# A change to a kernel

A Trainium2 kernel in raw Bass. Each change is traced through the code before it is run; then its result is given, and at the end why.

## The inputs

From the reference program:

~~~python
D_MODEL = 1024
BATCH = 1
SEQ = 2048
DEPTH = 1
N_META = 16
EXPAND = 2
D_MIX = EXPAND * D_MODEL
POOL_WINDOWS = (2, 4, 8, 16)
N_POOL_GROUPS = len(POOL_WINDOWS)
D_POOL = D_MIX // 4
POOL_GROUP = D_POOL // N_POOL_GROUPS
MAX_WINDOW = max(POOL_WINDOWS)
D_SSM = D_MIX - D_POOL
SSM_HEAD_DIM = 64
N_SSM_HEADS = D_SSM // SSM_HEAD_DIM
N_SSM_GROUPS = 4
HEADS_PER_GROUP = N_SSM_HEADS // N_SSM_GROUPS
D_STATE = 128
CONV_WIDTH = 4
CHUNK = 128
D_XBC = D_SSM + 2 * N_SSM_GROUPS * D_STATE
D_IN_PROJ = D_POOL + D_SSM + D_XBC + N_SSM_HEADS
META_PAD = (-N_META) % CHUNK
D_FF = 4 * D_MODEL
EPS = 1e-5
kernel_name = "hymba_pool_ssd_hybrid"
_drawn_inputs = setup_inputs
def setup_inputs(seed: int = 0) -> dict:
    key = jax.random.key(seed)
    ks = jax.random.split(key, 20)
    f32 = jnp.float32
    nrm = lambda k, shape, s: jax.random.normal(k, shape, f32) * s
    dt0 = jnp.exp(jax.random.uniform(ks[8], (DEPTH, N_SSM_HEADS), f32, np.log(1e-3), np.log(1e-1)))
    return {
        "x": nrm(ks[0], (BATCH, SEQ, D_MODEL), 1.0),
        "meta": nrm(ks[1], (N_META, D_MODEL), 1.0),
        "norm_mix_w": 1.0 + nrm(ks[2], (DEPTH, D_MODEL), 0.05),
        "w_in": nrm(ks[3], (DEPTH, D_MODEL, D_IN_PROJ), D_MODEL ** -0.5),
        "pool_w": nrm(ks[4], (DEPTH, N_POOL_GROUPS, POOL_GROUP, POOL_GROUP), POOL_GROUP ** -0.5),
        "pool_scale": 1.0 + nrm(ks[5], (DEPTH, D_POOL), 0.1),
        "conv_w": nrm(ks[6], (DEPTH, CONV_WIDTH, D_XBC), CONV_WIDTH ** -0.5),
        "conv_b": nrm(ks[7], (DEPTH, D_XBC), 0.02),
        "dt_bias": dt0 + jnp.log(-jnp.expm1(-dt0)),
        "a_log": jnp.log(jax.random.uniform(ks[9], (DEPTH, N_SSM_HEADS), f32, 1.0, 16.0)),
        "d_skip": 1.0 + nrm(ks[10], (DEPTH, N_SSM_HEADS), 0.1),
        "ssm_norm_w": 1.0 + nrm(ks[11], (DEPTH, D_SSM), 0.05),
        "w_out": nrm(ks[12], (DEPTH, D_MIX, D_MODEL), D_MIX ** -0.5),
        "norm_ffn_w": 1.0 + nrm(ks[13], (DEPTH, D_MODEL), 0.05),
        "w_ff1": nrm(ks[14], (DEPTH, D_MODEL, D_FF), D_MODEL ** -0.5),
        "w_ff2": nrm(ks[15], (DEPTH, D_FF, D_MODEL), D_FF ** -0.5),
        "norm_f_w": 1.0 + nrm(ks[16], (D_MODEL,), 0.05),
    }
def setup_inputs(seed=0):
    import zlib
    import numpy as np
    out = dict(_drawn_inputs(seed))
    spreads = {}
    factors = {'meta': 2.752, 'conv_b': 2.846}
    for name, (base, spread) in spreads.items():
        noise = np.random.default_rng([zlib.crc32(name.encode()), seed]).standard_normal(out[name].shape)
        drawn = base * np.exp(spread * noise) if base else spread * noise
        out[name] = __import__('jax').numpy.asarray(drawn.astype(out[name].dtype))
    for name, factor in factors.items():
        out[name] = (out[name] * factor).astype(out[name].dtype)
    return out
~~~

## The kernel

This version passes the check below. Parts that the changes do not touch are left out, as marked.

~~~python
from contextlib import ExitStack
import concourse.bass as bass
from concourse import mybir
P = 128
D_MODEL, SEQ, N_META = 1024, 2048, 16
D_POOL, D_SSM, HEAD = 512, 1536, 64
GROUPS, HEADS_PER_GROUP = 4, 6
HEADS = GROUPS * HEADS_PER_GROUP
GW = HEADS_PER_GROUP * HEAD
D_FF = 4096
EPS = 1e-5
FAR = -1e30
# ... lines 13 to 18 left out
CH = TB // P
KT = D_MODEL // P
CONV_TILES = (D_SSM + 2 * GROUPS * P) // P
STEPS = GROUPS * CH
# ... lines 23 to 25 left out
UNITS = U_OUT + 16
# ... lines 27 to 54 left out
    def __init__(self, sem, per_block, start=1, first=None):
        self.sem, self.per_block, self.start = sem, per_block, start
        self.first = per_block if first is None else first
    def wait(self, eng, b, n):
        assert self.start + n >= 1
        done = self.first + (b - 1) * self.per_block if b else 0
        eng.wait_ge(self.sem, done + (self.start + n))
class Steps:
    def __init__(self, eng, sem):
        self.eng, self.sem, self.n = eng, sem, 0
    def mark(self, ins):
        self.n += 1
        ins.then_inc(self.sem, 1)
        return self.n
    def wait(self, n):
        self.eng.wait_ge(self.sem, n)
    def link(self, ins):
        self.wait(self.mark(ins))
# ... lines 73 to 93 left out
    return sum(conv_tile(m) is not None for m in range(unit_of(b, v) + 1))
# ... lines 95 to 106 left out
def build(nc, x, meta, norm_mix_w, w_in, pool_w, pool_scale, conv_w, conv_b, dt_bias, a_log,
          d_skip, ssm_norm_w, w_out, norm_ffn_w, w_ff1, w_ff2, norm_f_w, out):
    ctx = ExitStack()
    with ctx:
# ... lines 111 to 144 left out
        xw = sb("xw", [P, GW])
# ... lines 146 to 149 left out
        S = sb("S", [P, GROUPS, GW])
        hist = sb("hist", [P, CONV_TILES, 3])
        phist = sb("phist", [P, 4, 16])
        tri = sb("tri", [P, P])
# ... lines 154 to 183 left out
        s_both = at("s_both", [P, 2, GW], h_at, F32R)
        xw_both = at("xw_both", [P, 2, GW], h_at + 3072, F32R)
# ... lines 186 to 217 left out
        bank = [ctx.enter_context(nc.psum_tensor(f"bank{i}", [P, 512], F32)) for i in range(4)]
# ... lines 219 to 274 left out
        zc_ps = sig("zc_ps", STEPS)
        xb_ready = sig("xb_ready", STEPS)
        exp_ready = sig("exp_ready", STEPS)
        zs_ready = sig("zs_ready", STEPS)
        xw_ready = sig("xw_ready", STEPS)
        g_ready = sig("g_ready", STEPS)
        cs_split_hi = sig("cs_split_hi", 2 * STEPS, 1, 0)
        s_split_lo = sig("s_split_lo", STEPS, 1, 0)
        xw_split_hi = sig("xw_split_hi", STEPS, 1, 0)
# ... lines 284 to 289 left out
        gated = sig("gated", STEPS)
        state_ready = sig("state_ready", STEPS)
# ... lines 292 to 322 left out
        dve_sem, pool_sem, act_sem = sem("dve_step"), sem("pool_step"), sem("act_step")
# ... lines 324 to 359 left out
        def softplus_rest(steps, rows, n, chunks, part=None):
# ... lines 361 to 428 left out
        def low_part(pool, N):
            if N >= UNITS:
                return
            pool.wait_ge(w_hi_ready, N + 1)
            nc.gpsimd.tensor_tensor(w_lo[:, N % 2, :], raw[:, N % RING, :],
                                    w_hi[:, N % 2, :].bitcast(F32), ALU.subtract
                                    ).then_inc(w_lo_ready, 1)
# ... lines 436 to 516 left out
        def mixer_plan(b):
            per_group = ITEMS_G if b else UNITS_G
            for g in range(1, GROUPS + 1):
                for c in range(CH):
                    n = g * per_group + 2 * c
                    n1, n2 = (n, (n + 1,)) if g < GROUPS else (None, (pool_item(b) + c,))
                    if b and g < GROUPS and c == CH - 1:
                        n2 = (n + 1, n + 2)
                    yield (g - 1) * CH + c, g - 1, c, n1, n2
        def z_part(c):
            return F[:, F_Z + c * GW:F_Z + (c + 1) * GW]
        with nc.Block() as block:
            @block.sync
            def _(sp):
# ... lines 531 to 564 left out
                initial = [s for s in signals if s.start and s not in (state_ready, up_out, *sums_loaded)]
# ... lines 566 to 624 left out
                                 w_ff1[0, :, c:c + 2 * P].rearrange("(k p) c -> p k c", p=P)
                                 ).then_inc(pair_loaded[p % 2], 16)
                for b in range(BLOCKS):
# ... lines 628 to 636 stand in the diff
                        g, j = divmod(n, UNITS_G)
                        if g >= 2 or g == 1 and j >= 5:
                            after = {5: 0, 7: 1, (0 if b else 1): 2, 3: 3}.get(j)
                            done = g if j >= 5 else g - 1
                            if after is not None and 0 < done < GROUPS:
# ... lines 642 to 645 left out
                    for d in range(2):
                        for i, kp in enumerate(OUT_ORDER):
                            load(N0 + U_OUT + d * 8 + i,
# ... lines 649 to 659 left out
                            if b == LAST and (d, i) == (0, 6):
                                yT_ps.wait(sp, b, STEPS)
                                up_out.wait(sp, b, ups(b))
                                state_ready.wait(sp, b, STEPS)
# ... lines 664 to 666 left out
                    if b < LAST:
                        for n in range(RING - 2):
                            load(N0 + UNITS + n, in_unit(n))
# ... lines 670 to 676 left out
                    if b < LAST:
                        for n in (RING - 2, RING - 1):
                            load(N0 + UNITS + n, in_unit(n))
# ... lines 680 to 828 left out
            def _(pool):
# ... lines 830 to 837 left out
                pool.affine_select(out=tri[:, :], in_=ones[:, :], compare_op=ALU.is_ge,
# ... lines 839 to 852 left out
                low_part(pool, 0)
                low_part(pool, 1)
                steps = Steps(pool, pool_sem)
                def inverse_root(b, dst, src, sums, nsum, count, n_out):
                    sums.wait(pool, b, nsum)
                    steps.link(nc.gpsimd.tensor_tensor(src, src, eps[:, 0:n_out], ALU.add))
# ... lines 859 to 879 left out
                for b in range(BLOCKS):
                    N0 = b * UNITS
                    for n in range(UNITS_G):
                        if b and n == 0:
                            inverse_root(b - 1, r2[:, :], ssf[:, :], h_sumsq, CH, h_rstd, CH)
                        low_part(pool, N0 + n + 2)
                    for q, g, c, n1, n2 in mixer_plan(b):
                        if b == 0 and n1 is not None:
                            low_part(pool, N0 + n1 + 2)
                        if b:
                            cs_split_hi.wait(pool, b, 2 * q + 1)
# ... lines 891 to 893 left out
                            cs_split_hi.wait(pool, b, 2 * q + 2)
                            nc.gpsimd.tensor_tensor(s_both[:, 1, :], S[:, g, :],
                                                    s_both[:, 0, :].bitcast(F32), ALU.subtract
# ... lines 897 to 901 left out
                        steps.link(nc.gpsimd.tensor_tensor(by_head(ty[:, :]), by_head(xb[:, :]),
                                                           per_head(dsk, 0, g), ALU.mult))
                        def carry():
                            nc.gpsimd.tensor_tensor(by_head(S[:, g, :]), by_head(S[:, g, :]),
                                                    per_head(cd, c, g), ALU.mult
                                                    ).then_inc(scd_ready.sem, 1)
                        gains_ready.wait(pool, b, 1)
# ... lines 909 to 920 stand in the diff
                    inverse_root(b, rsy[:, :], ssy[:, :], ssy_ready, STEPS, rsy_ready, 1)
                    for d in range(2):
                        for u in range(8):
                            low_part(pool, N0 + U_OUT + d * 8 + u + 2)
# ... lines 925 to 928 left out
                def left_sum(p, name):
                    a11, a12, a21, a22 = [left_quarter(p, x) for x in ("11", "12", "21", "22")]
                    s1, s2, s34 = w_sum
                    if name == "s1":
# ... lines 933 to 935 left out
                        ins = nc.gpsimd.tensor_tensor(s1[:, :, :], a21, a22, ALU.add)
                    if name == "s2":
# ... lines 938 to 940 left out
                        ins = nc.gpsimd.tensor_tensor(s2[:, :, :], s1[:, :, :], a11, ALU.subtract)
                    if name == "s3":
# ... lines 943 to 946 left out
                        ins = nc.gpsimd.tensor_tensor(s34[:, :, :], a11, a21, ALU.subtract)
                    if name == "s4":
                        pool.wait_ge(w1_sum, 4 * p + 2)
                        pool.wait_ge(w1_lo_dve, lows_before(7 * p + 4, "dve"))
                        ins = nc.gpsimd.tensor_tensor(s34[:, :, :], a12, s2[:, :, :], ALU.subtract)
# ... lines 952 to 992 left out
                def second_sum(c, name):
# ... lines 994 to 1005 left out
                    elif name != "t3":
# ... lines 1007 to 1023 left out
                for n in range(len(final_tiles)):
                    i = slice(n, n + 1)
                    pool.wait_ge(f_sumsq, n + 1)
                    steps.link(nc.gpsimd.tensor_tensor(f_stat[:, 0, i], f_stat[:, 0, i],
# ... lines 1028 to 1031 left out
            def _(act):
# ... lines 1033 to 1037 left out
                nc.scalar.activation(m_n, m_in, ACT.Copy, scale=rstd[0:16, 1:2]
# ... lines 1039 to 1052 left out
                for t in (0, 2):
                    nc.scalar.activation(h[:, t, :], h[:, t, :], ACT.Copy, scale=r2[:, t:t + 1]
                                         ).then_inc(p_xn, 1)
                for k in range(KT):
                    act.wait_ge(p_ps, k + 1)
                    nc.scalar.activation(hnT_hi[:, k, :], bank[k % 2][:, :], ACT.Copy,
# ... lines 1059 to 1068 left out
                def evac(b, v):
# ... lines 1070 to 1073 left out
                    if piece:
# ... lines 1075 to 1079 left out
                        nc.scalar.activation(pre[:, s, 0:GW], ps[:, 0:GW], ACT.Tanh, scale=0.5)
                        nc.scalar.activation(acc[:, s, 0:GW], ps[:, 0:GW], ACT.Copy, scale=0.5
# ... lines 1082 to 1086 left out
                    if ct is not None:
                        w3 = par[:, W_CONV + 60 + ct:W_CONV + 61 + ct]
                        hist_read = steps.mark(nc.scalar.activation(
                            pre[:, s, 0:3], hist[:, ct, :], ACT.Copy))
# ... lines 1091 to 1093 left out
                        nc.scalar.activation(hist[:, ct, :], ps[:, TB - 3:TB], ACT.Copy)
                        nc.scalar.activation(pre[:, s, 3:3 + TB], ps, ACT.Copy
                                             ).then_inc(up_evac.sem, 1)
                    elif n < U_POOL:
                        nc.scalar.activation(pre[:, s, 0:TB], ps, ACT.Tanh, scale=0.5)
                        nc.scalar.activation(acc[:, s, 0:TB], ps, ACT.Copy, scale=0.5
                                             ).then_inc(up_evac.sem, 1)
                    else:
                        i = n - U_POOL
                        hist_read = steps.mark(nc.scalar.activation(
                            pre[:, s, 0:16], phist[:, i, :], ACT.Copy))
                        nc.scalar.activation(pre[:, s, 16:16 + TB], ps, ACT.Copy)
                        steps.wait(hist_read)
                        nc.scalar.activation(phist[:, i, :], ps[:, TB - 16:TB], ACT.Copy
                                             ).then_inc(up_evac.sem, 1)
                def tanh(b, v):
                    if v is None or item_conv(b, v) is None:
# ... lines 1111 to 1114 left out
                def norm_tile(b, k):
                    hn_ps.wait(act, b, k + 1)
                    nc.scalar.activation(hnT_hi[:, k, :], bank[2 + k % 2][:, :], ACT.Copy,
                                         scale=par[:, W_NMIX + k:W_NMIX + k + 1]
                                         ).then_inc(hn_hi.sem, 1)
                def h_tile(b, k, dst, src):
                    hT_ps.wait(act, b, k + 1)
                    nc.scalar.activation(dst, src, ACT.Copy,
# ... lines 1123 to 1131 left out
                def h_scale(b, t):
                    h_rstd.wait(act, b, 1)
                    h_stored.wait(act, b, 16 * CH)
                    nc.scalar.activation(h[:, t, :], h[:, t, :], ACT.Copy, scale=r2[:, t:t + 1]
                                         ).then_inc(h_scaled.sem, 1)
                def right_high(i):
# ... lines 1138 to 1146 left out
                    for s in range(2):
                        k = slice(2 * s, 2 * s + 2)
                        nc.scalar.activation(hi[:, k, :], src[:, k, :], ACT.Copy).then_inc(b_hi, 1)
                def y_high(b, q):
                    g, c = divmod(q, CH)
                    yT_ps.wait(act, b, q + 1)
                    if b and q == 0:
                        hT_stored.wait(act, b - 1, 16)
# ... lines 1155 to 1160 stand in the diff
                                         ).then_inc(yn_ready.sem, 1)
                def y_squares(b, q):
                    gated.wait(act, b, q + 1)
                    rsy_ready.wait(act, b, q)
                    yn_ready.wait(act, b, q)
                    nc.scalar.activation(yo[:, :], y[:, :], ACT.Square, scale=GW ** -0.5,
# ... lines 1167 to 1176 left out
                for b in range(BLOCKS):
                    N0 = b * UNITS
                    dtT_ps.wait(act, b, 1)
                    nc.scalar.activation(win_tmp[0:2 * HEADS, 0:TB], bank[2][0:2 * HEADS, :], ACT.Copy
# ... lines 1181 to 1184 left out
                    for n in range(ITEMS_G if b else UNITS_G):
                        if b == 0:
                            high_part(act, N0 + n + 2)
                        evac(b, n)
                        if b == 0 and n == 4:
                            act.wait_ge(c_pe, PW_TURNED)
                            for i in range(4):
                                last = nc.scalar.activation(pw[:, i, :], bank[3][:, i * P:(i + 1) * P],
                                                            ACT.Copy,
# ... lines 1194 to 1197 left out
                            nv_ready.wait(act, b, 1)
                            nc.scalar.activation(ev[:, :], nv[:, :], ACT.Exp
                                                 ).then_inc(ev_ready.sem, 1)
# ... lines 1201 to 1207 stand in the diff
                            nc.scalar.activation(dte[:, :], dte[:, :], ACT.Exp
                                                 ).then_inc(gains_ready.sem, 1)
                            acsT_ps.wait(act, b, 1)
                            nc.scalar.activation(acsT, bank[3][0:HEADS, :], ACT.Copy
                                                 ).then_inc(acsT_ready.sem, 1)
                    pending = None
                    for q, g, c, n1, n2 in mixer_plan(b):
                        if n1 is not None:
                            if b == 0:
                                high_part(act, N0 + n1 + 2)
                            evac(b, n1)
                            tanh(b, pending)
                        if b:
                            yoff_ps.wait(act, b, q)
                            nc.scalar.activation(c_both[:, 0, :],
                                                 group_tile(g, 1)[:, c * P:(c + 1) * P],
                                                 ACT.Copy).then_inc(cs_split_hi.sem, 1)
                        sums_loaded[c].wait(act, b, 16 * (g + 1))
                        ydiag_ps.wait(act, b, q)
                        for r in range(HEADS_PER_GROUP):
                            o = c * HEADS + g * HEADS_PER_GROUP + r
# ... lines 1229 to 1238 stand in the diff
                        xb_ps.wait(act, b, q + 1)
                        ty_ready.wait(act, b, q)
                        xw_ready.wait(act, b, q)
                        if b == 0:
                            state_ps.wait(act, b, q - 1 if q else 0)
                        nc.scalar.activation(b_both[q % 2][:, 0, :] if b else b_plain[:, q % 2, :],
# ... lines 1245 to 1250 stand in the diff
                            nc.scalar.activation(zs[:, :], bank[3][:, 0:GW], ACT.Copy
                                                 ).then_inc(zs_ready.sem, 1)
                        if q:
                            y_squares(b, q - 1)
# ... lines 1255 to 1266 stand in the diff
                            evac(b, n)
                        pending = n2[-1]
                    y_squares(b, STEPS - 1)
                    y_high(b, STEPS - 2)
                    for d in range(2):
                        for u in range(8):
                            high_part(act, N0 + U_OUT + d * 8 + u + 2)
                            if d == 0 and u == 0:
                                y_norm(b, STEPS - 1)
                            if d == 0 and u < 2:
                                for i in (2 * u, 2 * u + 1):
                                    up_out.wait(act, b, pool_item(b) + i + 1)
                                    nc.scalar.activation(T_hi[:, i, :], F[:, i * TB:(i + 1) * TB],
                                                         ACT.Copy).then_inc(pool_hi.sem, 1)
# ... lines 1281 to 1289 left out
                            if d == 0 and u in (5, 6):
                                rstd_ready.wait(act, b, 1)
                                for t in (2 * (u - 5), 2 * (u - 5) + 1):
                                    nc.scalar.activation(xn[:, t, :], xn[:, t, :], ACT.Copy,
# ... lines 1294 to 1302 left out
                def left_high(g):
# ... lines 1304 to 1316 left out
                    nc.scalar.activation(hi, left_source(g), ACT.Copy).then_inc(w1_hi, 1)
                def relu_square(n):
# ... lines 1319 to 1333 left out
                    if pos is None:
# ... lines 1335 to 1341 left out
                def refill_high(r):
# ... lines 1343 to 1346 left out
                    for s in range(2):
                        k = slice(2 * s, 2 * s + 2)
                        nc.scalar.activation(hi[:, k, :], refill[i % 3][:, k, :], ACT.Copy
                                             ).then_inc(refill_hi, 1)
                def bg_highs(j, n):
                    act.wait_ge(bg_sum, 4 * (j + 1))
                    act.wait_ge(bg_stored, 16 * (7 * j + 1))
                    nc.scalar.activation(bg_high[n], h[:, n + 1, :], ACT.Copy
                                         ).then_inc(bg_hi, 1)
                def second_high(q):
# ... lines 1357 to 1366 left out
                    elif q == 1:
# ... lines 1368 to 1371 left out
                    for s in range(2):
                        k = slice(2 * s, 2 * s + 2)
                        nc.scalar.activation(hi[:, k, :], src[:, k, :], ACT.Copy).then_inc(w2_hi, 1)
                def t_high(x):
# ... lines 1376 to 1383 left out
                    for s in range(2):
                        k = slice(2 * s, 2 * s + 2)
                        nc.scalar.activation(hi[:, k, :], t_raw[x % 2][:, k, :], ACT.Copy
# ... lines 1387 to 1397 left out
                for g in range(PRODS):
# ... lines 1399 to 1403 left out
                    elif 3 <= g < 5:
                        h_scale(LAST, 2 * g - 6)
                        h_scale(LAST, 2 * g - 5)
                    elif 6 <= g < 10:
# ... lines 1408 to 1412 left out
                    if n is not None:
# ... lines 1414 to 1437 left out
            def _(pe):
# ... lines 1439 to 1535 left out
                def z_unit(b, s, g, c):
# ... lines 1537 to 1541 left out
                    for k in range(KT):
                        for j, (t, w) in enumerate(((hnT_hi, whi), (hnT_hi, wlo), (hnT_lo, whi))):
                            mm = nc.tensor.matmul(
                                bank[s][:, 0:GW].rearrange("p (u c) -> p u c", c=P),
# ... lines 1546 to 1580 left out
                def slot1(b, q, g, c):
# ... lines 1582 to 1585 left out
                    if c == 0:
                        up_out.wait(pe, b, g * (ITEMS_G if b else UNITS_G) + 5)
                        if b == 0 and q == 0:
                            state_ready.wait(pe, b, 0)
# ... lines 1590 to 1595 left out
                    if b == 0:
                        zs_ready.wait(pe, b, q)
# ... lines 1598 to 1602 left out
                    nc.tensor.matmul(bank[3][:, GW:GW + P], group_tile(g, 0)[:, cols],
                                     group_tile(g, 1)[:, cols], start=True, stop=True
                                     ).then_inc(zc_ps.sem, 1)
                def y_offset(b, q, g, c):
                    if b == 0:
                        state_ready.wait(pe, b, q)
                        nc.tensor.matmul(bank[7][:, 0:GW], group_tile(g, 1)[:, c * P:(c + 1) * P],
                                         S[:, g, :], start=True, stop=True).then_inc(yoff_ps.sem, 1)
                        return
                    s_split_lo.wait(pe, b, q + 1)
                    for j, (i, o) in enumerate(((0, 0), (0, 1), (1, 0))):
                        mm = nc.tensor.matmul(bank[7][:, 0:GW], c_both[:, i, :], s_both[:, o, :],
# ... lines 1615 to 1623 left out
                def diagonal(b, q):
                    g_ready.wait(pe, b, q + 1)
                    xw_ready.wait(pe, b, q + 1)
# ... lines 1627 to 1636 left out
                def state(b, q):
                    yo_ready.wait(pe, b, q + 1)
                    if b == 0:
                        xw_ready.wait(pe, b, q + 1)
                        nc.tensor.matmul(bank[7][:, 0:GW], b_plain[:, q % 2, :], xw[:, :],
# ... lines 1642 to 1644 left out
                    for j, (i, o) in enumerate(((0, 0), (0, 1), (1, 0))):
                        mm = nc.tensor.matmul(bank[7][:, 0:GW], b_both[q % 2][:, i, :],
                                              xw_both[:, o, :], start=(j == 0), stop=(j == 2))
                    mm.then_inc(state_ps.sem, 1)
                def running_totals(b):
                    dA_ready.wait(pe, b, 1)
                    nc.tensor.matmul(bank[2][:, 128:128 + NB], tri[:, :], dA[:, :],
# ... lines 1652 to 1654 left out
                for b in range(BLOCKS):
# ... lines 1656 to 1665 left out
                    for n in range(ITEMS_G if b else UNITS_G):
# ... lines 1667 to 1678 left out
                        if b == 0 and n in (1, 2):
# ... lines 1680 to 1682 left out
                            for g in (2 * n - 2, 2 * n - 1):
                                nc.tensor.matmul(bank[4 + g][:, 0:GW],
                                                 m_tok[:, D_SSM + g * P:D_SSM + (g + 1) * P],
                                                 m_xw[:, g * GW:(g + 1) * GW], start=True,
# ... lines 1687 to 1693 left out
                        if b and 1 <= n < 5:
                            for k in (2 * n - 2, 2 * n - 1):
                                if k == 0:
                                    dtT_ready.wait(pe, b, 1)
                                elif k == 1:
                                    nv_ready.wait(pe, b, 1)
# ... lines 1700 to 1710 stand in the diff
                            else:
                                pe.wait_ge(c_act, PW_SCALED)
                            for c in range(CH):
# ... lines 1714 to 1717 left out
                    for q, g, c, n1, n2 in mixer_plan(b):
                        if n1 is not None:
                            unit(b, n1)
# ... lines 1721 to 1727 left out
                        for n in n2:
# ... lines 1729 to 1744 left out
                    def after_mixer(t):
                        if t == 0:
                            xb_ready.wait(pe, b, STEPS)
                        elif t == 2:
                            gated.wait(pe, b, STEPS)
                        elif t == 3:
                            state_ready.wait(pe, b, STEPS)
# ... lines 1752 to 1772 left out
                def bank_free(p, m):
                    if m == 1 and p >= 2:
                        pe.wait_ge(relu_done, 4 * (p - 2) + 1)
                    elif m in (6, 5, 4) and p >= 2:
                        pe.wait_ge(c_op, 6 * (p - 2) + {6: 3, 5: 6, 4: 5}[m])
                    elif m in (2, 7, 3):
                        pe.wait_ge(c_op, 6 * p + {2: 1, 7: 2, 3: 4}[m])
                    elif p == 0 and m in (1, 6):
                        up_evac.wait(pe, LAST, ups(LAST))
                    elif p == 1 and m in (1, 6):
                        down_add.wait(pe, LAST, CH + 1 + BANK1[m])
                    elif p == 1:
# ... lines 1785 to 1841 left out
            def _(dve):
# ... lines 1843 to 1846 left out
                nc.vector.tensor_scalar(par[:, 0:100], bank[1][:, 0:100], 0.5, None, ALU.mult)
# ... lines 1848 to 1850 left out
                nc.vector.tensor_tensor(
                    m_hT, bank[2][:, 0:128].rearrange("p (k t) -> p k t", t=16),
                    par[:, W_NMIX:W_NMIX + KT].unsqueeze(2).to_broadcast([P, KT, 16]),
                    ALU.mult).then_inc(c_vec, 1)
# ... lines 1855 to 1858 left out
                steps.link(nc.vector.tensor_copy(wdt_hi, wdt[:, :, :]))
                steps.link(nc.vector.tensor_tensor(wdt_lo, wdt[:, :, :],
# ... lines 1861 to 1876 left out
                for k in range(KT):
                    dve.wait_ge(p_hi, k + 1)
                    nc.vector.scalar_tensor_tensor(
                        hnT_lo[:, k, :], bank[k % 2][:, :],
                        par[:, W_NMIX + k:W_NMIX + k + 1], hnT_hi[:, k, :].bitcast(F32),
                        ALU.mult, ALU.subtract).then_inc(p_lo, 1)
# ... lines 1883 to 1905 left out
                steps.link(nc.vector.tensor_tensor(dtw[0:16, 0:HEADS], dtt[0:16, 0:HEADS],
                                                   dte[0:16, 0:HEADS], ALU.mult))
# ... lines 1908 to 1914 left out
                nc.vector.tensor_tensor(
                    by_head(m_xw), by_head(m_tok[:, 0:D_SSM]),
                    dtw[0:16, 0:HEADS].unsqueeze(2).to_broadcast([16, HEADS, HEAD]), ALU.mult
# ... lines 1918 to 1922 left out
                def meta_states(n):
# ... lines 1924 to 1926 left out
                    for g in (2 * n - 4, 2 * n - 3):
                        dve.wait_ge(c_pe, 6 + g)
                        carried = nc.vector.tensor_copy(S[:, g, :], bank[4 + g][:, 0:GW])
                    if n == 3:
                        carried.then_inc(state_ready.sem, state_ready.start)
                def taps(b, n):
                    ct = None if n is None else item_conv(b, n)
                    if ct is None:
# ... lines 1935 to 1937 left out
                    for k in (2, 1, 0):
                        w = par[:, W_CONV + 20 * k + ct:W_CONV + 20 * k + ct + 1]
                        ins = nc.vector.scalar_tensor_tensor(
                            acc[:, s, 0:TB], pre[:, s, k:k + TB], w, acc[:, s, 0:TB],
                            ALU.mult, ALU.add)
                        if k:
                            steps.link(ins)
                    ins.then_inc(tap_ready.sem, 1)
                def finish(b, v):
                    if v is None:
                        return
                    s = v % 2
                    if piece_of(b, v):
                        g, c = piece_of(b, v)
                        up_evac.wait(dve, b, v + 1)
                        gated.wait(dve, b, (g - 1) * CH + c + 1 if g else 0)
                        nc.vector.scalar_tensor_tensor(z_part(c), pre[:, s, 0:GW], 1.0,
                                                       acc[:, s, 0:GW], ALU.add, ALU.mult
                                                       ).then_inc(up_out.sem, 1)
                        return
                    n = unit_of(b, v)
                    ct = conv_tile(n)
                    if n < U_POOL:
                        if ct is not None:
                            th_ready.wait(dve, b, convs_upto(b, v))
                        else:
                            up_evac.wait(dve, b, v + 1)
                        g, j = divmod(n, UNITS_G)
                        if n >= UNITS_G and j == 0:
                            state_ps.wait(dve, b, (g - 1) * CH if g >= 2 else 0)
                        nc.vector.scalar_tensor_tensor(group_tile(g, j), pre[:, s, 0:TB], 1.0,
                                                       acc[:, s, 0:TB], ALU.add, ALU.mult
                                                       ).then_inc(up_out.sem, 1)
                        return
                    i = n - U_POOL
                    up_evac.wait(dve, b, v + 1)
                    E_ = TB + 16
                    res = F[:, i * TB:(i + 1) * TB]
                    cur, first = pre[:, s, :], 0
                    bufs = [acc[:, s, :], win_tmp[:, :], acc[:, s, :]]
                    for lev in range(i + 1):
                        sh = 1 << lev
                        lo = first + sh
                        if lev == i:
                            steps.link(nc.vector.tensor_tensor(res, cur[:, 16:E_],
                                                               cur[:, 16 - sh:E_ - sh], ALU.add))
                        else:
                            dst = bufs[lev]
                            steps.link(nc.vector.tensor_tensor(dst[:, lo:E_], cur[:, lo:E_],
                                                               cur[:, first:E_ - sh], ALU.add))
                            cur, first = dst, lo
                    nc.vector.scalar_tensor_tensor(res, res, 1.0 / (2 << i), pre[:, s, 16:E_],
                                                   ALU.mult, ALU.subtract
                                                   ).then_inc(up_out.sem, 1)
                def norm_low(b, k):
                    hn_hi.wait(dve, b, k + 1)
                    nc.vector.scalar_tensor_tensor(
                        hnT_lo[:, k, :], bank[2 + k % 2][:, :],
                        par[:, W_NMIX + k:W_NMIX + k + 1], hnT_hi[:, k, :].bitcast(F32),
                        ALU.mult, ALU.subtract).then_inc(hn_lo.sem, 1)
                def y_finish(b, q):
# ... lines 1999 to 2002 left out
                    if b == 0:
                        zs_ready.wait(dve, b, q + 1)
# ... lines 2005 to 2009 left out
                    steps.link(nc.vector.tensor_tensor(y[:, :], bank[6][:, 0:GW], ty[:, :],
                                                       ALU.add))
                    nc.vector.tensor_tensor(y[:, :], y[:, :], gate, ALU.mult
                                            ).then_inc(gated.sem, 1)
                def state_add(b, q):
# ... lines 2015 to 2017 left out
                    nc.vector.tensor_tensor(S[:, g, :], bank[7][:, 0:GW], S[:, g, :], ALU.add
                                            ).then_inc(state_ready.sem, 1)
                def xw_low(b, q):
                    xw_split_hi.wait(dve, b, q + 1)
                    nc.vector.tensor_tensor(xw_both[:, 1, :], xw[:, :],
                                            xw_both[:, 0, :].bitcast(F32), ALU.subtract
                                            ).then_inc(xw_split_lo.sem, 1)
                def y_low(b, q):
# ... lines 2026 to 2028 left out
                    nc.vector.tensor_tensor(T_lo[tiles],
                                            bank[2][:, 0:GW].rearrange("p (i t) -> p i t", t=P),
# ... lines 2031 to 2040 left out
                for b in range(BLOCKS):
                    last_item = (ITEMS_G if b else UNITS_G) - 1
                    for n in range(last_item + 1):
                        taps(b, n)
                        if n == 0:
                            dt_raw.wait(dve, b, 1)
                            steps.link(nc.vector.tensor_tensor(
# ... lines 2048 to 2050 left out
                            nc.vector.scalar_tensor_tensor(nv[:, :], v[:, :], -1.0, v[:, :],
                                                           ALU.mult, ALU.min
# ... lines 2053 to 2055 left out
                        if n:
                            finish(b, n - 1)
                        if n == 2:
                            ev_ready.wait(dve, b, 1)
                            softplus_rest(steps, P, NB, CH, 0)
# ... lines 2061 to 2067 stand in the diff
                                                             bank[2][:, 256:256 + NB]))
                            nc.vector.tensor_tensor(dte[:, :], alast[:, :], acs[:, :],
                                                    ALU.subtract).then_inc(acs_ready.sem, 1)
                    pending = last_item
                    for q, g, c, n1, n2 in mixer_plan(b):
                        if q == 0:
                            finish(b, pending)
                        if q == 0:
# ... lines 2076 to 2093 stand in the diff
                                [P, HEADS_PER_GROUP, P]), ALU.mult).then_inc(g_ready.sem, 1)
                        xb_ready.wait(dve, b, q + 1)
                        if b:
                            nc.vector.tensor_tensor(b_both[q % 2][:, 1, :],
                                                    bank[4 + q % 2][:, GW:GW + P],
# ... lines 2099 to 2102 left out
                        nc.vector.tensor_tensor(by_head(xdt[:, :]), by_head(xb[:, :]),
                                                per_head(dtt, c, g), ALU.mult)
                        nc.vector.tensor_tensor(by_head(xw[:, :]), by_head(xb[:, :]),
                                                per_head(dtw, c, g), ALU.mult
                                                ).then_inc(xw_ready.sem, 1)
                        if q > 1:
# ... lines 2109 to 2117 stand in the diff
                        nc.vector.tensor_tensor(by_head(yo[:, :]), by_head(bank[7][:, 0:GW]),
                                                per_head(ea, c, g), ALU.mult
                                                ).then_inc(yo_ready.sem, 1)
# ... lines 2121 to 2130 stand in the diff
                    y_finish(b, STEPS - 1)
                    state_add(b, STEPS - 1)
                    y_low(b, STEPS - 2)
                    finish(b, pending - 1)
                    finish(b, pending)
# ... lines 2136 to 2168 left out
                def c_ops(p, i):
# ... lines 2170 to 2182 left out
                    elif m == 6:
                        dve.wait_ge(c_op, 6 * p + 1)
                        ins = nc.vector.tensor_tensor(u2, ps, p1, ALU.add)
                    elif m == 7:
                        ins = nc.vector.tensor_tensor(u3, ps, p1, ALU.add)
                    elif m == 5:
                        dve.wait_ge(c_op, 6 * p + 3)
                        ins = nc.vector.tensor_tensor(c22, ps, u3, ALU.add)
                    elif m == 4:
                        dve.wait_ge(c_op, 6 * p + 4)
                        ins = nc.vector.tensor_tensor(c21, u3, ps, ALU.subtract)
                    else:
                        ins = nc.vector.tensor_tensor(c12, ps, u2, ALU.add)
# ... lines 2196 to 2228 left out
                def accumulate(x, t):
# ... lines 2230 to 2236 left out
                    for n, (name, sign) in enumerate(todo):
# ... lines 2238 to 2240 left out
                        if sign > 0:
                            ins = nc.vector.tensor_tensor(dst, src, dst, ALU.add)
                        else:
                            ins = nc.vector.tensor_tensor(dst, dst, src, ALU.subtract)
                        if n == len(todo) - 1:
                            ins.then_inc(acc_done, 1)
                def final_scale(n):
# ... lines 2248 to 2250 left out
                    nc.vector.scalar_tensor_tensor(
                        final_tile(n), final_tile(n), f_stat[:, 1, n:n + 1], norm_w[:, :],
                        ALU.mult, ALU.mult).then_inc(f_out, 1)
# ... lines 2254 to 2307 left out
~~~

## The check

Each version is built for the chip and then run in the instruction-level simulator with its race detector on. The run must end, and the outputs must be finite and agree with the reference within bounds. A version can fail by a data race, a semaphore race, a deadlock, NaN or inf, wrong values, a read of memory that it has not written, or a refusal by the build. The simulator fills memory that was never written with NaN and refuses most reads of bytes that still belong to an earlier tile.

## Change 1, to the kernel above

~~~diff
--- before.py
+++ after.py
@@ -628,9 +628,9 @@
                     N0 = b * UNITS
                     for n in range(RING, U_OUT):
                         load(N0 + n, in_unit(n))
-                        if n == (8 if b else 10):
+                        if n == (8 if b else 11):
                             store_sums(b)
-                        if n == (8 if b else 11):
+                        if n == (8 if b else 12):
                             sums_stored.wait(sp, b, 16 * GROUPS)
                             for c in range(CH):
                                 load_sums(b, 0, c)
@@ -909,12 +909,14 @@
                         if b:
                             s_split_lo.wait(pool, b, q + 1)
                             carry()
-                        else:
+                        elif n1 is not None:
                             low_part(pool, N0 + n2[0] + 2)
                         yo_ready.wait(pool, b, q + 1)
                         nc.gpsimd.tensor_tensor(ty[:, :], ty[:, :], yo[:, :], ALU.add
                                                 ).then_inc(ty_ready.sem, 1)
                         if b == 0:
+                            if n1 is None:
+                                low_part(pool, N0 + n2[0] + 2)
                             yoff_ps.wait(pool, b, q + 1)
                             state_ready.wait(pool, b, q)
                             carry()
@@ -1155,6 +1157,14 @@
                     nc.scalar.activation(T_hi[:, 4 + 3 * g:7 + 3 * g, c * P:(c + 1) * P],
                                          bank[2][:, 0:GW].rearrange("p (i t) -> p i t", t=P),
                                          ACT.Copy).then_inc(yT_hi.sem, 1)
+                def s_high(b, q):
+                    state_ready.wait(act, b, q)
+                    nc.scalar.activation(s_both[:, 0, :], S[:, q // CH, :], ACT.Copy
+                                         ).then_inc(cs_split_hi.sem, 1)
+                def xw_high(b, q):
+                    xw_ready.wait(act, b, q + 1)
+                    nc.scalar.activation(xw_both[:, 0, :], xw[:, :], ACT.Copy
+                                         ).then_inc(xw_split_hi.sem, 1)
                 def y_norm(b, q):
                     rsy_ready.wait(act, b, q + 1)
                     nc.scalar.activation(y[:, :], y[:, :], ACT.Copy, scale=rsy
@@ -1201,7 +1211,7 @@
                         if b and 1 <= n < 5:
                             for k in (2 * n - 2, 2 * n - 1):
                                 h_tile(b - 1, k, hT[:, k, :], bank[2 + k % 2][:, :])
-                        if n == 6:
+                        if n == (6 if b else 7):
                             acs_ready.wait(act, b, 1)
                             nc.scalar.activation(ea[:, :], acs[:, :], ACT.Exp)
                             nc.scalar.activation(cd[:, :], alast[:, :], ACT.Exp)
@@ -1229,10 +1239,8 @@
                             fall = nc.scalar.activation(E[:, r, :], sums[:, c, r, :], ACT.Relu,
                                                         scale=-1.0, bias=acs[:, o:o + 1])
                         falls = steps.mark(fall)
-                        if b:
-                            state_ready.wait(act, b, q)
-                            nc.scalar.activation(s_both[:, 0, :], S[:, g, :], ACT.Copy
-                                                 ).then_inc(cs_split_hi.sem, 1)
+                        if b and n1 is not None:
+                            s_high(b, q)
                         steps.wait(falls)
                         nc.scalar.activation(E[:, :, :], E[:, :, :], ACT.Exp, scale=-1.0
                                              ).then_inc(exp_ready.sem, 1)
@@ -1245,6 +1253,8 @@
                                              bank[4 + q % 2][:, GW:GW + P], ACT.Copy)
                         nc.scalar.activation(xb[:, :], bank[4 + q % 2][:, 0:GW], ACT.Copy
                                              ).then_inc(xb_ready.sem, 1)
+                        if b and n1 is None:
+                            s_high(b, q)
                         if b == 0:
                             zc_ps.wait(act, b, q + 1)
                             gated.wait(act, b, q)
@@ -1255,12 +1265,12 @@
                         if q > 1:
                             y_high(b, q - 2)
                         tanh(b, n1)
+                        if b and n1 is None:
+                            xw_high(b, q)
                         if q:
                             y_norm(b, q - 1)
-                        if b:
-                            xw_ready.wait(act, b, q + 1)
-                            nc.scalar.activation(xw_both[:, 0, :], xw[:, :], ACT.Copy
-                                                 ).then_inc(xw_split_hi.sem, 1)
+                        if b and n1 is not None:
+                            xw_high(b, q)
                         if b == 0:
                             high_part(act, N0 + n2[0] + 2)
                         for n in n2:
@@ -1700,11 +1710,11 @@
                                 else:
                                     hT_ready.wait(pe, b - 1, k - 1)
                                 h_transposes(b - 1, k, bank[2 + k % 2])
-                        if n == 5:
+                        if n == (5 if b else 6):
                             if b:
                                 hT_ready.wait(pe, b - 1, KT - 1)
                             running_totals(b)
-                        if n == 6:
+                        if n == (6 if b else 7):
                             acs_ready.wait(pe, b, 1)
                             if b:
                                 hT_ready.wait(pe, b - 1, KT)
@@ -2061,7 +2071,7 @@
                         if n == 3:
                             softplus_rest(steps, P, NB, CH, 1)
                             softplus_rest(steps, P, NB, CH, 2).then_inc(dA_ready.sem, 1)
-                        if n == 5:
+                        if n == (5 if b else 6):
                             cs_ready.wait(dve, b, 1)
                             steps.link(nc.vector.tensor_copy(acs[:, :], bank[2][:, 128:128 + NB]))
                             steps.link(nc.vector.tensor_copy(alast[:, :],
@@ -2076,18 +2086,21 @@
                             gains_ready.wait(dve, b, 1)
                             steps.link(nc.vector.tensor_tensor(dtw[:, :], dtt[:, :], dte[:, :],
                                                                ALU.mult))
+                        cb = bank[3][:, GW:GW + P]
+                        def mask():
+                            zc_ps.wait(dve, b, q + 1)
+                            return steps.mark(nc.vector.tensor_tensor(cb, cb, tri[:, :], ALU.mult))
+                        if n1 is None:
+                            masked = mask()
                         if q:
                             y_finish(b, q - 1)
                             state_add(b, q - 1)
                         taps(b, n1)
                         if b and q and c == 0:
                             finish(b, pending)
-                        if b == 0:
-                            zs_ready.wait(dve, b, q + 1)
-                        else:
-                            zc_ps.wait(dve, b, q + 1)
-                        cb = bank[3][:, GW:GW + P]
-                        steps.link(nc.vector.tensor_tensor(cb, cb, tri[:, :], ALU.mult))
+                        if n1 is not None:
+                            masked = mask()
+                        steps.wait(masked)
                         exp_ready.wait(dve, b, q + 1)
                         nc.vector.tensor_tensor(
                             E[:, :, :], E[:, :, :], cb.unsqueeze(1).to_broadcast(
@@ -2109,9 +2122,11 @@
                             y_low(b, q - 2)
                         if b:
                             xw_low(b, q)
-                        if c and n1 is not None or b == 0 and q == STEPS - 1:
-                            finish(b, held if q == STEPS - 1 else pending)
+                        if c and n1 is not None:
+                            finish(b, pending)
                         finish(b, n1)
+                        if b and n1 is None and c >= 2:
+                            finish(b, pending - 1)
                         yoff_ps.wait(dve, b, q + 1)
                         ty_ready.wait(dve, b, q)
                         ssy_ready.wait(dve, b, q)
@@ -2121,10 +2136,8 @@
                         taps(b, n2[0])
                         if b == 0 and n1 is not None and c == CH - 1:
                             finish(b, n2[-1])
-                        if b == 0 and q == STEPS - 2:
-                            held = pending
-                        elif c and n1 is None and q < STEPS - 1:
-                            finish(b, pending)
+                        if b == 0 and n1 is None and c >= 2:
+                            finish(b, pending - 1)
                         if len(n2) > 1:
                             finish(b, n2[0])
                         pending = n2[-1]
~~~

### Trace

1. Hunks in diff order.
 - SP: in block 0 `store_sums` moves from unit 10 to 11 and the `load_sums` loop from 11 to 12.
 - Pool: in the last group of block 0, `low_part` moves behind the `ty` add.
 - ACT: `s_high` and `xw_high` helpers are added, touching `s_both`, `xw_both`, `cs_split_hi`, `xw_split_hi`.
 - ACT gains work moves from n 6 to 7 in block 0.
 - ACT: with `n1 is None`, `s_high` moves behind the `xb` copy and `xw_high` before `y_norm`.
 - PE: running totals (bank 2) move from n 5 to 6, and the `acs_ready` work moves from 6 to 7, in block 0.
 - DVE: the `acs` copies move from n 5 to 6 in block 0.
 - DVE: `mask()` on `bank[3][:, GW:GW+P]` waits only for `zc_ps`. In the last group it precedes `y_finish(q-1)`.
 - DVE: the pool finishes are rescheduled and `held` is removed.

2. Does the block 0 start-up shift close a cycle? DVE at n=6 runs `taps(6)` and `finish(5)`, then waits for `cs_ready`, which PE supplies at its n=6. PE at n=7 waits for `acs_ready`, given by DVE at n=6. ACT at n=7 has already issued `high_part(9)` and `evac(7)` before waiting for the same signal. Block 0 has eight units per group (`last_item = UNITS_G - 1`), so n=7 exists and `gains_ready` is produced before q=0. No cycle appears in the printed lines.

3. Can SP starve the mixer? `store_sums` sits behind load 11, and its source `acsT_ready` comes at n=7. The first use of sums is q=0, after `high_part(10)`. Load 12 reuses the raw slot of unit 12-RING. The value of RING is left out; `RING - 2` makes it at least 3, so the slot's previous unit is at most 9, whose high part is issued at n=7 before the acs work. Its low part is Pool's iteration n=7. Both precede the sums wait.

4. Does Pool's moved `low_part` block `carry`? At q=12, n2 is the first pool item and `low_part(N0+n2[0]+2)` waits for `w_hi_ready`. ACT issues `high_part` for that number after `zs` and `y_norm`, neither of which waits on the carry of the same q. The `ty` add now comes earlier than before, and `carry` still follows `low_part`. The later weight is first needed two units on, so nothing earlier depends on it.

5. Splits for b>0, last group. `cs_split_hi` must give 2q+1 for `c_both` and 2q+2 for `s_both`. The order is still `c_both` then `s_high`; at q=12 the values are 25 and 26. `s_high(12)` waits for `state_ready` 12 from `state_add(11)`, which DVE issues after `mask` and `y_finish(11)`. Neither waits for an `s_high(12)` product: `zc_ps` comes from the group tiles. The old reader of `s_both` is closed by `yoff_ps.wait(act, b, q)` earlier in the same trip.
 `xw_high(12)` waits for `xw_ready` 13. DVE produces that after E and `xb_ready`, which ACT gave before. The former readers of `xw_both` on PE finished before `state_add(11)`, which reads bank 7 after the state product and precedes the new `xw`. This closes.

6. Pool finishes. Pool items come at q=12, 13, 14, 15; call them p0 to p3. At q=14 `pending` is p1, so `finish(pending - 1)` handles p0. At q=15 `pending` is p2, so p1 is handled. The tail then has `pending` = p3 and handles p2 and p3. Each is finished once and in order.
 Does `evac` need a finish that lies behind it? ACT evacuates p2 at the end of q=14 into the parity slot of p0. DVE finishes p0 in q=14 after waits on `yoff_ps`, `ty_ready`, `ssy_ready`, whose ACT parts precede that evac. No cycle. For b>0, item 35 is finished at q=12 after `y_finish(11)`, so its `gated` wait of 12 is met.

7. Does early `mask()` deadlock in the last group? At q=12 it waits for `zc_ps` 13. PE `slot1` shows waits on `up_out` and `zs_ready` 12; `zs(11)` needs only `gated` 11, from `y_finish(10)`. In block 0 `y_offset(12)` waits for `state_ready` 12, which DVE now gives after the mask, so `slot1(12)` must precede `y_offset(12)` on PE. The name `slot1` and its place do not decide it.

8. Is the mask on bank 3 ordered against other engines? Bank 3 in block 0 holds z in columns 0:GW (0:384) and the score product in 384:512. PE is closed: DVE waits for `zc_ps` q+1, and the next `slot1` waits for `g_ready`, which DVE's E product gives, and for `zs_ready`; its other waits are partly left out.
 ACT reads the same bank: `nc.scalar.activation(zs[:, :], bank[3][:, 0:GW], ...)`, incrementing `zs_ready`, after `zc_ps.wait(act, b, q + 1)` and `gated.wait(act, b, q)`. The old DVE line `zs_ready.wait(dve, b, q + 1)` put both the mask and the following E product after this read. The new `mask()` has only `zc_ps.wait(dve, b, q + 1)`.

9. What other edge could order them? Take b=0, q=0. ACT goes through `exp_ready`, the B copy, `xb_ready`, then the `zs` copy, with `gated` 0 already met. DVE takes `taps(n1)`, waits for `zc_ps` 1, writes bank 3, waits for `exp_ready` 1 and reads `cb` for E. `exp_ready` and `xb_ready` precede `zs` on ACT, so neither shows `zs` complete. In the other direction ACT waits for `xw_ready` 0, `ty_ready` 0 and `gated` 0 among others, and none of its waits before `zs` shows the mask complete. Nothing puts the mask before `zs` or after it. At q=5 the picture is the same with `gated` 5, which DVE gives in `y_finish(4)`, before the mask.

10. The last group differs for the mask. At q=12 it precedes `y_finish(11)`, whose `gated` 12 lets ACT read z, so the mask comes first there. The E product comes after `y_finish(11)` and still reads bank 3 unordered with `zs(12)`. For b>0 z comes from F and ACT does not run the `zs` copy, so those blocks close.

11. Do disjoint columns excuse it? The Trainium skill's PSUM page says that ScalarE and VectorE on one bank and quadrant at once collide even at disjoint columns and for read with read. It says to guard by bank × quadrant, not by address. Both operands span all 128 partitions, so every quadrant is shared. Overlap is plausible by timing: after `exp_ready`, DVE streams 768 elements from `cb` while ACT makes a 128-column and a 384-column copy and then starts `zs`. By the ScalarE page's rate the two copies take roughly 0.8 µs; the E product at 0.96 GHz takes about as long, and the mask itself may wait.

12. Weighing. The counts, split orders and finishes close. The PE order in step 7 is unseen and stays open. The fault met first is in block 0, q=0: DVE's write of bank 3 under `mask()` and the E read after it have no order with ACT's `zs` read, since the `zs_ready` wait was dropped. The bytes are disjoint, so wrong values would not follow by byte overlap; the failure forecast is a PSUM bank conflict reported as a race. The doubt is whether the detector counts disjoint columns of one bank.

Verdict before the run: it fails with a data race (chance of passing: 42 in 100).

### Result

The version failed with a data race.

~~~text
PsumBankConflict: PSUM bank conflict (core 0): Activation READ(bank3) and the earlier DVE WRITE(bank3) both use PSUM bank 3, partitions 0-31, and nothing orders them: the earlier instruction is DVE instruction #116 and engine Activation is only synchronized with DVE instructions through #111.
Prior Instruction I-24340 : DVE TensorTensor wait:S[zc_ps]>=2 out=[dt.float32@bank3_set+384:[[512, 128], [1, 128]]] in=[dt.float32@bank3_set+384:[[512, 128], [1, 128]], dt.float32@tri_set:[[128, 128], [1, 128]]] op=AluOpType.mult  update:S[dve_step]++1
Current Instruction I-4035 : ACT Activation wait:S[gated]>=1 out=[dt.float32@zs_set:[[384, 128], [1, 384]]] in=[dt.float32@bank3_set:[[512, 128], [1, 384]], 0, 1, 0] func=ActivationFunctionType.Copy  update:S[zs_ready]++1
  F
~~~

## Trying a fix

Steps 8 to 10 found it: the DVE write waiting for `zc_ps` 2 is `mask()` at q=1, and the Activation read waiting for `gated` 1 is the `zs` copy. One `zs_ready` wait before the later mask also orders the last group's E product, step 10's second case.

~~~diff
--- before.py
+++ after.py
@@ -2099,4 +2099,6 @@
                         if b and q and c == 0:
                             finish(b, pending)
+                        if b == 0:
+                            zs_ready.wait(dve, b, q + 1)
                         if n1 is not None:
                             masked = mask()
~~~

Outside the last group, mask and E product follow the `zs` read again. In the last group the early mask precedes the `gated` increment that lets ACT read, and the E product now follows that read. The wait stands after `y_finish(q - 1)`, which supplies `gated` q, so it adds no cycle. What remains is the unseen PE order of `slot1` before `y_offset`, and any later fault that the stop at q=1 hid. Chance of passing: 83 in 100.

The patched version passed the check.

The pass confirms the cause; the patched version was not run on a chip. The patch cures the fault and keeps the last group's early mask; in block 0 the E product again waits for `zs`, as does the mask outside that group.

The tries' "at q=1" is false: `gated.wait(act, b, q)` adds a start, at least 1 under the assert at q=0. Values 2 and 1 then mean q=0.

## Why change 1 failed

The message and the Trainium skill's PSUM page decide it: two engines on one bank and quadrant need ordering even at disjoint columns. Before the change, DVE's `zs_ready` wait supplied it. By that page overlapping accesses on a chip raise an error, spoil reads and mostly drop colliding writes, though a write colliding only with a read landed intact; so a chip is exposed too, depending on timing.

The trace in hindsight. The forecast was right. Step 8 found the lost `zs_ready` wait; step 9 showed that no other edge replaces it, with q=0 as the message fits.

Step 7 is false in "`zs(11)` needs only `gated` 11": it also waits for `zc_ps` 12. Step 6 is false for b>0 where it puts p0's finish after the waits on `yoff_ps`, `ty_ready` and `ssy_ready`: there `finish(b, pending - 1)` stands before them, and only block 0's comes after. Its answer of no cycle is not shaken, since `xw_low(b, q)`, just before, waits for an ACT copy that also precedes that evac.

The result settles step 12's doubt: disjoint columns of one bank count as a conflict. Step 10's second exposure, the E read in the last group, is closed by the patched version's wait. Step 7's open PE order in block 0 is settled by that run, which keeps the early mask there and ends: `zc_ps` 13 does not depend on the `state_ready` 12 that comes after the mask. For b>0 step 5 rests on the same unseen order, since `y_offset(12)` there waits for a split of `s_high(12)`; the same run settles it. Step 3's RING bound is a guess from `RING - 2`.

To carry over. When a wait of one engine on another is dropped or replaced, check whether the two still read or write the same PSUM bank and quadrant, whatever the columns, with no other edge that orders them. If the old wait is kept, check that it does not sit ahead of what that signal needs.
